# Gate projection with hi and lo weight parts packed in one stationary tile, and the last row block's final normalisation and store cut into two pieces

A Trainium2 kernel in raw Bass, reviewed for correctness before it was run.

## The reference

~~~python
import jax, jax.numpy as jnp
from jax import lax
import numpy as np
D_MODEL = 2048
BATCH = 1
SEQ = 512
DEPTH = 1
W_CONV = D_MODEL // 2
CONV_GROUPS = 8
W_MLSTM = D_MODEL - W_CONV
N_HEADS_M = 4
HEAD_DIM_M = W_MLSTM // N_HEADS_M
CONV_WIDTH = 3
CHUNK = 64
D_FF = 5632
LN_EPS = 1e-5
HEAD_NORM_EPS = 1e-6
N_IN = 3 * W_CONV + 4 * W_MLSTM + 2 * N_HEADS_M
kernel_name = "hybrid_shortconv_mlstm_convffn_deepnorm"
def causal_dwconv(u, w, b=None):
    s = u.shape[1]
    up = jnp.pad(u, ((0, 0), (CONV_WIDTH - 1, 0), (0, 0)))
    y = w[0] * up[:, 0:s]
    for j in range(1, CONV_WIDTH):
        y = y + w[j] * up[:, j:j + s]
    return y if b is None else y + b
def layer_norm(x, g, b):
    xf = x.astype(jnp.float32)
    mu = jnp.mean(xf, axis=-1, keepdims=True)
    var = jnp.mean(jnp.square(xf - mu), axis=-1, keepdims=True)
    y = (xf - mu) * lax.rsqrt(var + LN_EPS) * g.astype(jnp.float32) + b.astype(jnp.float32)
    return y.astype(x.dtype)
def head_layer_norm(h, g):
    mu = jnp.mean(h, axis=-1, keepdims=True)
    var = jnp.mean(jnp.square(h - mu), axis=-1, keepdims=True)
    return (h - mu) * lax.rsqrt(var + HEAD_NORM_EPS) * g.astype(jnp.float32)
def mlstm_chunkwise(q, k, v, i_pre, f_pre):
    f32 = jnp.float32
    bsz, s, nh, dh = q.shape
    nc = s // CHUNK
    def to_chunks(t):
        return t.astype(f32).reshape(bsz, nc, CHUNK, nh, dh).transpose(1, 0, 3, 2, 4)
    def gate_chunks(t):
        return t.astype(f32).reshape(bsz, nc, CHUNK, nh).transpose(1, 0, 3, 2)
    qc = to_chunks(q) * (dh ** -0.5)
    kc = to_chunks(k)
    vc = to_chunks(v)
    ic = gate_chunks(i_pre)
    lfc = gate_chunks(jax.nn.log_sigmoid(f_pre.astype(f32)))
    causal = jnp.tril(jnp.ones((CHUNK, CHUNK), dtype=bool))
    def step(carry, xs):
        c_state, n_state, m_state = carry
        qb, kb, vb, ib, lfb = xs
        bcum = jnp.cumsum(lfb, axis=-1)
        g_tot = bcum[..., -1]
        log_d = bcum[..., :, None] - bcum[..., None, :] + ib[..., None, :]
        log_d = jnp.where(causal, log_d, -jnp.inf)
        inter_log = bcum + m_state[..., None]
        m_t = jnp.maximum(inter_log, jnp.max(log_d, axis=-1))
        d_w = jnp.exp(log_d - m_t[..., None])
        scores = jnp.einsum('bhtd,bhsd->bhts', qb, kb) * d_w
        inter_w = jnp.exp(inter_log - m_t)
        num = (jnp.einsum('bhts,bhse->bhte', scores, vb)
               + inter_w[..., None] * jnp.einsum('bhtd,bhde->bhte', qb, c_state))
        den = jnp.sum(scores, axis=-1) + inter_w * jnp.einsum('bhtd,bhd->bht', qb, n_state)
        h = num / jnp.maximum(jnp.abs(den), jnp.exp(-m_t))[..., None]
        w_log = g_tot[..., None] - bcum + ib
        m_new = jnp.maximum(g_tot + m_state, jnp.max(w_log, axis=-1))
        w = jnp.exp(w_log - m_new[..., None])
        decay = jnp.exp(g_tot + m_state - m_new)
        c_new = decay[..., None, None] * c_state + jnp.einsum('bhs,bhsd,bhse->bhde', w, kb, vb)
        n_new = decay[..., None] * n_state + jnp.einsum('bhs,bhsd->bhd', w, kb)
        return (c_new, n_new, m_new), h
    init = (jnp.zeros((bsz, nh, dh, dh), f32),
            jnp.zeros((bsz, nh, dh), f32),
            jnp.zeros((bsz, nh), f32))
    _, h = lax.scan(step, init, (qc, kc, vc, ic, lfc))
    return h.transpose(1, 0, 3, 2, 4).reshape(bsz, s, nh, dh)
def hybrid_mixer(x, w_in, b_gates, w_sc_conv, mh_gain, w_out):
    bsz, s, _ = x.shape
    proj = jnp.einsum('bsd,dn->bsn', x, w_in)
    splits = [W_CONV, 2 * W_CONV, 3 * W_CONV,
              3 * W_CONV + W_MLSTM, 3 * W_CONV + 2 * W_MLSTM,
              3 * W_CONV + 3 * W_MLSTM, 3 * W_CONV + 4 * W_MLSTM]
    c_b, c_c, c_h, q, k, v, o, gates = jnp.split(proj, splits, axis=-1)
    y_conv = c_b * causal_dwconv(c_c * c_h, w_sc_conv)
    gates = gates + b_gates
    i_pre, f_pre = gates[..., :N_HEADS_M], gates[..., N_HEADS_M:]
    hd = (bsz, s, N_HEADS_M, HEAD_DIM_M)
    h = mlstm_chunkwise(q.reshape(hd), k.reshape(hd), v.reshape(hd), i_pre, f_pre)
    h = head_layer_norm(h, mh_gain.reshape(N_HEADS_M, HEAD_DIM_M))
    h = jax.nn.sigmoid(o.astype(jnp.float32)).reshape(hd) * h
    y_mlstm = h.reshape(bsz, s, W_MLSTM).astype(x.dtype)
    y = jnp.concatenate([y_conv, y_mlstm], axis=-1)
    return jnp.einsum('bsd,de->bse', y, w_out)
def conv_ffn(x, w_up, w_ffn_conv, b_ffn_conv, w_down):
    hid = jnp.einsum('bsd,df->bsf', x, w_up)
    hid = causal_dwconv(hid, w_ffn_conv, b_ffn_conv)
    val, gate = hid[..., :D_FF], hid[..., D_FF:]
    return jnp.einsum('bsf,fd->bsd', jax.nn.silu(gate) * val, w_down)
def setup_inputs(seed: int = 0) -> dict:
    key = jax.random.key(seed)
    ks = jax.random.split(key, 16)
    beta = (8 * DEPTH) ** -0.25
    nrm = jax.random.normal
    x = nrm(ks[0], (BATCH, SEQ, D_MODEL), jnp.float32)
    col_scale = jnp.ones((N_IN,), jnp.float32)
    col_scale = col_scale.at[2 * W_CONV:3 * W_CONV].set(beta)
    col_scale = col_scale.at[3 * W_CONV + 2 * W_MLSTM:3 * W_CONV + 3 * W_MLSTM].set(beta)
    w_in = nrm(ks[1], (DEPTH, D_MODEL, N_IN), jnp.float32) * (D_MODEL ** -0.5) * col_scale
    b_i = 0.1 * nrm(ks[2], (DEPTH, N_HEADS_M), jnp.float32)
    b_f = jnp.linspace(3.0, 6.0, N_HEADS_M, dtype=jnp.float32) + 0.1 * nrm(ks[3], (DEPTH, N_HEADS_M), jnp.float32)
    b_gates = jnp.concatenate([b_i, b_f], axis=-1)
    w_sc_conv = nrm(ks[4], (DEPTH, CONV_WIDTH, W_CONV), jnp.float32) * (CONV_WIDTH ** -0.5)
    mh_gain = 1.0 + 0.02 * nrm(ks[5], (DEPTH, W_MLSTM), jnp.float32)
    w_out = nrm(ks[6], (DEPTH, D_MODEL, D_MODEL), jnp.float32) * (D_MODEL ** -0.5) * beta
    ln1_g = 1.0 + 0.02 * nrm(ks[7], (DEPTH, D_MODEL), jnp.float32)
    ln1_b = 0.02 * nrm(ks[8], (DEPTH, D_MODEL), jnp.float32)
    w_up = nrm(ks[9], (DEPTH, D_MODEL, 2 * D_FF), jnp.float32) * (D_MODEL ** -0.5)
    w_ffn_conv = nrm(ks[10], (DEPTH, CONV_WIDTH, 2 * D_FF), jnp.float32) * (CONV_WIDTH ** -0.5)
    b_ffn_conv = 0.02 * nrm(ks[11], (DEPTH, 2 * D_FF), jnp.float32)
    w_down = nrm(ks[12], (DEPTH, D_FF, D_MODEL), jnp.float32) * (D_FF ** -0.5) * beta
    ln2_g = 1.0 + 0.02 * nrm(ks[13], (DEPTH, D_MODEL), jnp.float32)
    ln2_b = 0.02 * nrm(ks[14], (DEPTH, D_MODEL), jnp.float32)
    return {"x": x, "w_in": w_in, "b_gates": b_gates, "w_sc_conv": w_sc_conv,
            "mh_gain": mh_gain, "w_out": w_out, "ln1_g": ln1_g, "ln1_b": ln1_b,
            "w_up": w_up, "w_ffn_conv": w_ffn_conv, "b_ffn_conv": b_ffn_conv,
            "w_down": w_down, "ln2_g": ln2_g, "ln2_b": ln2_b}
def reference(x, w_in, b_gates, w_sc_conv, mh_gain, w_out, ln1_g, ln1_b,
              w_up, w_ffn_conv, b_ffn_conv, w_down, ln2_g, ln2_b):
    alpha = (2 * DEPTH) ** 0.25
    for l in range(DEPTH):
        mix = hybrid_mixer(x, w_in[l], b_gates[l], w_sc_conv[l], mh_gain[l], w_out[l])
        x = layer_norm(alpha * x + mix, ln1_g[l], ln1_b[l])
        ff = conv_ffn(x, w_up[l], w_ffn_conv[l], b_ffn_conv[l], w_down[l])
        x = layer_norm(alpha * x + ff, ln2_g[l], ln2_b[l])
    return x
_drawn_inputs = setup_inputs
def setup_inputs(seed=0):
    import zlib
    import numpy as np
    out = dict(_drawn_inputs(seed))
    spreads = {}
    factors = {'mh_gain': 21.367,
     'ln1_g': 2.709,
     'ln1_b': 2.721,
     'b_ffn_conv': 6.774,
     'ln2_g': 7.7,
     'ln2_b': 7.74}
    for name, (base, spread) in spreads.items():
        noise = np.random.default_rng([zlib.crc32(name.encode()), seed]).standard_normal(out[name].shape)
        drawn = base * np.exp(spread * noise) if base else spread * noise
        out[name] = __import__('jax').numpy.asarray(drawn.astype(out[name].dtype))
    for name, factor in factors.items():
        out[name] = (out[name] * factor).astype(out[name].dtype)
    return out
~~~

## The kernel before

This version passed the check below.

Parts that the change does not touch are left out, as marked.

~~~python
from contextlib import ExitStack
import concourse.bass as bass
from concourse import mybir
F32 = mybir.dt.float32
F32R = mybir.dt.float32r
ALU = mybir.AluOpType
ACT = mybir.ActivationFunctionType
P = 128
SEQ, D, W_CONV, W_ML, D_FF = 512, 2048, 1024, 1024, 5632
HEADS = 4
HD = W_ML // HEADS
TW = 2048
KD = D // P
NS = SEQ // P
ALPHA = 2.0 ** 0.25
LN_EPS, HEAD_EPS = 1e-5, 1e-6
Q_SCALE = float(HD) ** -0.5
RAW, SPLIT = 3, 2
FCH = 4
GROUPS = D_FF // P // FCH
BODY = 3 * FCH
TAIL = [896, 960, 1024, 1536]
LAST_DOWN = [(0, 2), (1, 2), (0, 3), (1, 3), (2, 2), (2, 3), (3, 2), (3, 3)]
FINISH_AT = [3, 4, 6, 7]
MIX = []
for _pair in range(HEADS // 2):
    MIX += [("v", _pair, q) for q in range(4)] + [("o", _pair, q) for q in range(4)]
    if _pair == 0:
        MIX += [("gates",)]
    MIX += [("qk", 2 * _pair + s, j) for s in range(2) for j in range(4)]
MIX += [("conv", c, j) for c in range(W_CONV // P) for j in range(3)]
N_MIX = len(MIX)
N_OUT = 2 * KD
OUT0 = N_MIX
FF0 = N_MIX + N_OUT
GR0 = FF0 + 2
CONV0 = MIX.index(("conv", 0, 0))
GATES = MIX.index(("gates",))
CONV_PEELED = 2
CONV_LOOP0 = CONV0 + 3 * CONV_PEELED
CONV_TURNS = (W_CONV // P - CONV_PEELED) // 2
assert CONV_LOOP0 % RAW == 0 and FF0 % RAW == 2 and FF0 % SPLIT == 1 and BODY % 6 == 0
LAST_QK = {MIX.index(("qk", h, 3)): h for h in range(HEADS)}
# ... lines 44 to 57 left out
SECOND = [[0, 0, 0, 2, 2, 2, 2, 2], [0, 0, 0, 0, 1, 1, 1, 1]]
WINDOW = window()
LAST_OUT = [2, 3, 0, 4, 1, 5, 6, 7]
B_O, B_S, B_V, B_GATES, B_TURN = 0, 2, 4, 7, 1
X_PARTS = [(0, 1), (1, 2), (2, 4), (4, 8), (8, 12), (12, 16)]
SC_AT = [0, 512, 896, 1152]
SC_W = [SEQ - P * j for j in range(NS)]
SC_ALL = sum(SC_W)
Y_CONV = 4096
G_X0, G_X1, G_T1, G_T2 = Y_CONV, Y_CONV + 768, Y_CONV + 1536, Y_CONV + 2048
HN_AT = Y_CONV + 1792
SC_BUF = Y_CONV + 4096 - SC_ALL
def build(nc, x_t, x_rows, w_mix, w_out, w_up, w_down, b_gates, conv_w, gain, ln1_cols, ffn_conv,
          ln1_rows, ln2_rows, ident_in, head_rows_in, causal_in, out):
    ctx = ExitStack()
    with ctx:
        def sb(name, shape, dt=F32, scope=ctx):
            return scope.enter_context(nc.sbuf_tensor(name, shape, dt))
        def sem(name):
            return ctx.enter_context(nc.semaphore(name))
# ... lines 78 to 118 left out
        ps = ctx.enter_context(nc.psum_tensor("ps", [P, 8, 512], F32))
# ... lines 120 to 123 left out
        y_ml = stream[:, 0:4096].rearrange("p (c e) -> p c e", c=NS)
        y_cv = stream[:, Y_CONV:Y_CONV + 4096].rearrange("p (k t) -> p k t", k=8)
        x_raw = stream[:, :].rearrange("p (k t) -> p k t", k=KD)
        rows = stream[:, :].rearrange("p (c n) -> p c n", c=NS)
        consts_in = sem("consts_in")
        x_in = [sem(f"x_in{i}") for i in range(len(X_PARTS))]
        first_in = [sem(f"first_in{i}") for i in range(4)]
        first_hi, first_lo = sem("first_hi"), sem("first_lo")
        raw_in = [sem(f"raw_in{i}") for i in range(RAW)]
        res_in = [sem(f"res_in{i}") for i in range(2)]
        ln1_in = sem("ln1_in")
        ln2_in = sem("ln2_in")
        x_hi, x_lo = sem("x_hi"), sem("x_lo")
        tile_hi, tile_lo, tile_done = sem("tile_hi"), sem("tile_lo"), sem("tile_done")
        pads = sem("pads")
        gate_dve, gate_act = sem("gate_dve"), sem("gate_act")
        gates_ready, gate_turned, gate_cols_ready = sem("gates_ready"), sem("gate_turned"), sem("gate_cols_ready")
        vp_hi, vp_lo, o_sig = sem("vp_hi"), sem("vp_lo"), sem("o_sig")
        qk_h, qk_l = sem("qk_h"), sem("qk_l")
        g_spread, decay_arg, decay_exp, decay_ready = sem("g_spread"), sem("decay_arg"), sem("decay_exp"), sem("decay_ready")
        scores_done, p_raw, p_h, p_l = sem("scores_done"), sem("p_raw"), sem("p_h"), sem("p_l")
        pv_done, norm_step, head_read = sem("pv_done"), sem("norm_step"), sem("head_read")
        head_var, head_std, y_ready = sem("head_var"), sem("head_std"), sem("y_ready")
        y_turned, ym_h, ym_l = sem("y_turned"), sem("ym_h"), sem("ym_l")
        conv_c, conv_u, conv_step, conv_y = sem("conv_c"), sem("conv_u"), sem("conv_step"), sem("conv_y")
        yc_h, yc_l = sem("yc_h"), sem("yc_l")
        z_ready, ln_step, ln_var, ln_std, zn_ready = sem("z_ready"), sem("ln_step"), sem("ln_var"), sem("ln_std"), sem("zn_ready")
        out_first = sem("out_first")
        x1_turned, x1_full_act, x1_full_dve = sem("x1_turned"), sem("x1_full_act"), sem("x1_full_dve")
        x1_h, x1_lo_pool, x1_lo_dve = sem("x1_h"), sem("x1_lo_pool"), sem("x1_lo_dve")
        rstd_step = sem("rstd_step")
# ... lines 155 to 176 left out
        block = ctx.enter_context(nc.Block())
        def conv_terms(eng, dst, src, pars, step, count):
            eng.tensor_scalar(dst[:, :], src[:, :], pars[2], pars[3], ALU.mult, ALU.add).then_inc(step, 1)
            for lag in (1, 2):
                eng.wait_ge(step, count + lag)
# ... lines 182 to 187 left out
        def _(sp):
            def load(src, n, s):
                if not (isinstance(n, int) and n < RAW):
                    sp.wait_ge(tile_lo, n - RAW + 1)
                sp.dma_start(raw[:, s % RAW, :], src).then_inc(raw_in[s % RAW], 16)
            def load_x(i):
                a, b = X_PARTS[i]
                sp.dma_start(x_raw[:, a:b, :], x_t[a:b].rearrange("k p t -> p k t")).then_inc(x_in[i], 16)
            def load_first(q):
                sp.dma_start(raw[:, 0, 512 * q:512 * q + 512], w_mix[0][:, 512 * q:512 * q + 512]).then_inc(first_in[q], 16)
            load_first(0)
            load_x(0)
# ... lines 200 to 220 left out
            load(w_up[1], FF0 + 1, FF0 + 1)
            def group(i, last):
                for j in range(6 if last else 8):
                    src = w_up[8 * i + 2 + j] if last else w_up[bass.ds(i * 8 + (2 + j), 1)].rearrange("o p n -> (o p) n")
                    load(src, i * BODY + (GR0 + j), GR0 + j)
                for j in range(4):
                    at = (6 if last else 8) + j
                    src = w_down[4 * i + j] if last else w_down[bass.ds(i * 4 + j, 1)].rearrange("o p n -> (o p) n")
                    load(src, i * BODY + (GR0 + at), GR0 + at)
            with sp.Fori(0, GROUPS - 1) as i:
                group(i, False)
            group(GROUPS - 1, True)
            sp.wait_ge(res_ready, NS)
            for r in range(2):
                sp.dma_start(ln_rows[:, r, :], ln2_rows[r].partition_broadcast(P)).then_inc(ln2_in, 16)
            for c in range(NS):
                sp.wait_ge(out_dve, c + 1)
                sp.dma_start(out[c * P:(c + 1) * P, 0:TAIL[c]], rows[:, c, 0:TAIL[c]]).then_inc(stored, 16)
                sp.wait_ge(out_pool, c + 1)
                sp.dma_start(out[c * P:(c + 1) * P, TAIL[c]:D], rows[:, c, TAIL[c]:D]).then_inc(stored, 16)
            sp.wait_ge(stored, 32 * NS)
        @block.gpsimd
        def _(pool):
            pool.memset(v_hi[:, :, :, HD:HD + 2].bitcast(F32), 1.0).then_inc(pads, 1)
            pool.memset(uc[:, 0:2], 0.0).then_inc(pads, 1)
            pool.memset(v_lo[:, :, :, HD:HD + 2].bitcast(F32), 0.0).then_inc(pads, 1)
            pool.memset(eps[:, 0:1], HEAD_EPS).then_inc(pads, 1)
            pool.memset(eps[:, 1:2], LN_EPS).then_inc(pads, 1)
            for dst, src in ((ident[:, :], ident_in), (causal[:, :], causal_in), (bg[:, :], b_gates),
                             (head_rows[:, :, :], head_rows_in), (cw[:, :, :], conv_w), (gain_c[:, :], gain),
                             (ln1_c[:, :, :], ln1_cols), (fc[:, :], ffn_conv)):
                pool.dma_start(dst, src).then_inc(consts_in, 16)
            pool.wait_ge(y_turned, 8)
            pool.dma_start(rows[:, 0:2, :], x_rows[0:2].rearrange("c p n -> p c n")).then_inc(res_in[0], 16)
            pool.wait_ge(yc_l, 8)
            pool.dma_start(rows[:, 2:4, :], x_rows[2:4].rearrange("c p n -> p c n")).then_inc(res_in[1], 16)
            pool.wait_ge(tile_done, FF0)
            for r in range(2):
                pool.dma_start(ln_rows[:, r, :], ln1_rows[r].partition_broadcast(P)).then_inc(ln1_in, 16)
            for m in [*range(KD), *range(KD, 2 * KD, 2)]:
                pool.wait_ge(x1_h, m + 1)
                pool.tensor_tensor(act_lo[:, m // KD, m % KD, :], x1_piece(m), act_hi[:, m // KD, m % KD, :].bitcast(F32),
                                   ALU.subtract).then_inc(x1_lo_pool, 1)
            pool.wait_ge(ln1_in, 32)
            pool.tensor_scalar(ln_rows[:, :, :], ln_rows[:, :, :], ALPHA, None, ALU.mult).then_inc(pool_step, 1)
            pool.wait_ge(x1_turned, KD)
            pool.wait_ge(pool_step, 1)
            for c in range(NS):
                pool.tensor_tensor(rows[:, c, :], rows[:, c, :], ln_rows[:, 0, :], ALU.mult).then_inc(pool_step, 1)
                pool.wait_ge(pool_step, c + 2)
                pool.tensor_tensor(rows[:, c, :], rows[:, c, :], ln_rows[:, 1, :], ALU.add).then_inc(res_ready, 1)
            pool.wait_ge(ln2_in, 32)
            for c in range(NS):
                part = rows[:, c, TAIL[c]:D]
                pool.wait_ge(tail_normed, c + 1)
                pool.tensor_tensor(part, part, ln_rows[:, 0, TAIL[c]:D], ALU.mult).then_inc(tail_step, 1)
                pool.wait_ge(tail_step, c + 1)
                pool.tensor_tensor(part, part, ln_rows[:, 1, TAIL[c]:D], ALU.add).then_inc(out_pool, 1)
        @block.scalar
        def _(act):
            def split(n, s, third):
                act.wait_ge(raw_in[s % RAW], third * 16 + (16 if s % RAW else 0))
                if not (isinstance(n, int) and n < SPLIT):
                    act.wait_ge(tile_done, n - SPLIT + 1)
                act.activation(w_hi[:, s % SPLIT, :], raw[:, s % RAW, :], ACT.Copy).then_inc(tile_hi, 1)
            def split_first(q):
                act.wait_ge(first_in[q], 16)
# ... lines 288 to 295 left out
            def mix_work(n):
                kind = MIX[n]
                h = LAST_QK.get(n)
                if n == GATES:
                    act.wait_ge(gate_dve, 5)
                    act.activation(g_x1[:, 256:768], g_x1[:, 256:768], ACT.Exp, scale=-1.0).then_inc(gate_act, 1)
                    act.wait_ge(gate_act, 1)
                    act.activation(g_x1[:, 256:768], g_x1[:, 256:768], ACT.Ln, bias=1.0).then_inc(gate_act, 1)
                if kind[0] == "v" and kind[2] == 3:
                    act.wait_ge(tile_done, n + 1)
                    if kind[1]:
                        act.wait_ge(pv_done, 2 * NS * kind[1])
# ... lines 308 to 310 left out
                if kind[0] == "o" and kind[2] == 3:
                    act.wait_ge(tile_done, n + 1)
                    for c in range(NS):
                        act.activation(y_ml[:, c, kind[1] * 512:kind[1] * 512 + 512], ps[:, B_O + c, :],
                                       ACT.Sigmoid).then_inc(o_sig, 1)
                if kind[0] == "qk":
                    act.wait_ge(tile_done, n + 1)
                    act.wait_ge(scores_done, NS * kind[1]) if kind[1] else None
                    act.activation(qk_hi[:, kind[2], :], ps[:, B_V + kind[2], :], ACT.Copy).then_inc(qk_h, 1)
# ... lines 320 to 380 left out
            def ln_sqrt(done, first, last):
                act.wait_ge(ln_var, done)
                act.activation(std[:, first:last], mv[:, first:last, 1], ACT.Sqrt, bias=eps[:, 1:2]).then_inc(ln_std, 1)
            for i in range(N_OUT - 1):
                n = OUT0 + i + 2
# ... lines 386 to 388 left out
                if i < 8:
                    act.wait_ge(tile_done, OUT0)
                    act.wait_ge(conv_y, 8)
                    act.activation(act_hi[:, :, i, :], y_cv[:, i, :].rearrange("p (a t) -> p a t", a=2),
# ... lines 393 to 399 left out
            def x1_hi_piece(m):
                wait_x1_full(act, m)
                act.activation(act_hi[:, m // KD, m % KD, :], x1_piece(m), ACT.Copy).then_inc(x1_h, 1)
            for m in range(KD + 1):
                if m == 4:
# ... lines 405 to 416 left out
            def hidden(i, pair):
# ... lines 418 to 420 left out
                if pair == 0:
                    act.wait_ge(tile_done, i * BODY + GR0)
                act.activation(h_hi[:, pair, :], f_prod[:, :], ACT.Copy).then_inc(h_h, 1)
            def group(i, last):
# ... lines 425 to 431 left out
            split(GR0, GR0, GR0 // 3)
            split(GR0 + 1, GR0 + 1, (GR0 + 1) // 3)
            with act.Fori(0, GROUPS - 1) as i:
                group(i, False)
            group(GROUPS - 1, True)
            for c in range(NS):
                ln_sqrt(3 + c, c, c + 1)
                act.wait_ge(tail_bias, c + 1)
                part = rows[:, c, TAIL[c]:D]
                act.activation(part, part, ACT.Identity, bias=nbias[:, c:c + 1],
                               scale=rstd[:, c:c + 1]).then_inc(tail_normed, 1)
        @block.vector
        def _(dve):
            def split(n, s):
                dve.wait_ge(tile_hi, n + 1)
                dve.tensor_tensor(w_lo[:, s % SPLIT, :], raw[:, s % RAW, :], w_hi[:, s % SPLIT, :].bitcast(F32),
                                  ALU.subtract).then_inc(tile_lo, 1)
            def split_first(q):
                dve.wait_ge(first_hi, q + 1)
                at = slice(512 * q, 512 * q + 512)
                dve.tensor_tensor(w_lo[:, 0, at], raw[:, 0, at], w_hi[:, 0, at].bitcast(F32), ALU.subtract).then_inc(first_lo, 1)
            def split_x(k):
                dve.wait_ge(x_hi, k + 1)
                dve.tensor_tensor(act_lo[:, :, k, :], x_raw[:, k, :].rearrange("p (a t) -> p a t", a=2),
                                  act_hi[:, :, k, :].bitcast(F32), ALU.subtract).then_inc(x_lo, 1)
            def doubling(first, last, op, count):
                for s in range(first, last):
                    src, dst = (g_x0, g_x1) if s % 2 == 0 else (g_x1, g_x0)
                    dve.wait_ge(gate_dve, count + s - first)
                    dve.tensor_tensor(dst[:, 256:768], src[:, 256:768], src[:, 256 - 2 ** s:768 - 2 ** s],
                                      op).then_inc(gate_dve, 1)
            def gates_a():
                dve.wait_ge(consts_in, 16 * 8)
                dve.wait_ge(tile_done, GATES + 1)
                dve.tensor_scalar(g_t1, ps[0:HEADS, B_GATES, :], bg[:, 0:1], None, ALU.add).then_inc(gate_dve, 1)
                dve.tensor_copy(g_t2, ps[32:32 + HEADS, B_GATES, :]).then_inc(gate_dve, 1)
                dve.memset(g_x0[:, 0:256], 0.0)
                dve.memset(g_x1[:, 0:256], 0.0).then_inc(gate_dve, 1)
                dve.wait_ge(gate_dve, 2)
                dve.tensor_scalar(g_t2, g_t2, bg[:, 1:2], None, ALU.add).then_inc(gate_dve, 1)
                dve.wait_ge(gate_dve, 4)
                dve.scalar_tensor_tensor(g_x1[:, 256:768], g_t2, -1.0, g_t2, ALU.mult, ALU.max).then_inc(gate_dve, 1)
            def gates_b():
                dve.wait_ge(gate_act, 2)
                dve.scalar_tensor_tensor(g_x0[:, 256:768], g_t2, 0.0, g_x1[:, 256:768], ALU.min,
                                         ALU.subtract).then_inc(gate_dve, 1)
            def gates_mid():
                dve.wait_ge(gate_dve, 15)
                dve.tensor_tensor(g_t1, g_t1, g_x1[:, 256:768], ALU.subtract).then_inc(gate_dve, 1)
                dve.tensor_copy(g_t2, g_x1[:, 256:768]).then_inc(gate_dve, 1)
                dve.wait_ge(gate_dve, 16)
                dve.tensor_copy(g_x0[:, 256:768], g_t1).then_inc(gate_dve, 1)
            def norm_heads(h):
                t = h * 13
                dve.wait_ge(pv_done, NS * (h + 1))
# ... lines 487 to 495 left out
                for c in range(NS):
                    dve.tensor_scalar(hn[:, c, :], ps[:, c, 0:HD], den[:, 3, c:c + 1], None,
                                      ALU.mult).then_inc(head_read, 1)
                for c in range(NS):
                    dve.wait_ge(head_read, NS * h + c + 1)
# ... lines 501 to 505 left out
                dve.wait_ge(head_std, h + 1)
                dve.reciprocal(rstd[:, :], std[:, :]).then_inc(norm_step, 1)
                dve.wait_ge(norm_step, t + 9)
                for c in range(NS):
                    dve.tensor_scalar(hn[:, c, :], hn[:, c, :], mv[:, c, 0:1], rstd[:, c:c + 1], ALU.subtract,
                                      ALU.mult).then_inc(norm_step, 1)
                for c in range(NS):
                    dve.wait_ge(norm_step, t + 10 + c)
                    dve.wait_ge(o_sig, NS * (h // 2 + 1))
                    y = y_ml[:, c, h * HD:(h + 1) * HD]
                    dve.tensor_tensor(y, y, hn[:, c, :], ALU.mult).then_inc(y_ready, 1)
            def mix_work(n):
                kind = MIX[n]
                if n - 1 in LAST_QK:
                    h = LAST_QK[n - 1]
                    dve.wait_ge(decay_ready, h + 1)
                    for j in range(NS):
                        dve.wait_ge(scores_done, NS * h + j + 1)
                        s = sc[:, SC_AT[j]:SC_AT[j] + SC_W[j]]
                        dve.scalar_tensor_tensor(s, ps[:, B_S + j % 2, 0:SC_W[j]], Q_SCALE, s, ALU.mult,
                                                 ALU.mult).then_inc(p_raw, 1)
                if n == GATES:
                    gates_a()
                if kind[0] == "v" and kind[2] == 3:
                    for c in range(NS):
                        dve.wait_ge(vp_hi, NS * kind[1] + c + 1)
                        dve.tensor_tensor(v_lo[:, c, :, 0:HD], ps[:, B_V + c, :].rearrange("p (h e) -> p h e", h=2),
                                          v_hi[:, c, :, 0:HD].bitcast(F32), ALU.subtract).then_inc(vp_lo, 1)
                if n == GATES + 4:
                    dve.wait_ge(gate_turned, 1)
# ... lines 536 to 538 left out
                if kind[0] == "qk":
                    dve.wait_ge(qk_h, 4 * kind[1] + kind[2] + 1)
                    dve.tensor_tensor(qk_lo[:, kind[2], :], ps[:, B_V + kind[2], :],
                                      qk_hi[:, kind[2], :].bitcast(F32), ALU.subtract).then_inc(qk_l, 1)
                h = LAST_QK.get(n)
                if h is not None:
# ... lines 545 to 644 left out
            def ln_norm(c):
                if c % 2 == 0:
                    dve.wait_ge(ln_std, c // 2 + 1)
                    dve.reciprocal(rstd[:, c:c + 2], std[:, c:c + 2]).then_inc(rstd_step, 1)
                    dve.wait_ge(rstd_step, c // 2 + 1)
                dve.tensor_scalar(rows[:, c, :], rows[:, c, :], mv[:, c, 0:1], rstd[:, c:c + 1], ALU.subtract,
                                  ALU.mult).then_inc(zn_ready, 1)
            for i in range(N_OUT):
                n = OUT0 + i + 2
                if i < N_OUT - 2 and i != KD - 1:
                    split(n, n)
                if i < 8:
                    dve.wait_ge(yc_h, i + 1)
                    dve.tensor_tensor(act_lo[:, :, i, :], y_cv[:, i, :].rearrange("p (a t) -> p a t", a=2),
                                      act_hi[:, :, i, :].bitcast(F32), ALU.subtract).then_inc(yc_l, 1)
                if i % KD == KD - 1:
                    half = i // KD
                    dve.wait_ge(res_in[half], 16)
                    for j, b in enumerate(LAST_OUT if half else range(8)):
                        if j == 0:
                            dve.wait_ge(out_first, half + 1)
                        if j == (3 if half else 4):
                            dve.wait_ge(tile_done, OUT0 + i + 1)
                        x = rows[:, 2 * half + b // 4, 512 * (b % 4):512 * (b % 4) + 512]
                        dve.scalar_tensor_tensor(x, x, ALPHA, ps[:, b, :], ALU.mult, ALU.add).then_inc(z_ready, 1)
                        if half == 0 and j == 7:
                            split(OUT0 + KD + 1, OUT0 + KD + 1)
# ... lines 672 to 684 left out
            for k in range(KD + 2):
                m = KD + k
                if k < KD and not full_on_act(m):
                    dve.wait_ge(x1_turned, m // 2 + 1)
                    wait_x1_lo(dve, m - 8)
                    dve.tensor_scalar(x1_piece(m), ps[:, x1_bank(m), m % 2 * 256:m % 2 * 256 + 256], ln1_c[:, 0, k:k + 1],
                                      ln1_c[:, 1, k:k + 1], ALU.mult, ALU.add).then_inc(x1_full_dve, 1)
                if k >= 2 and k % 2:
                    dve.wait_ge(x1_h, m - 1)
                    dve.tensor_tensor(act_lo[:, 1, k - 2, :], x1_piece(m - 2), act_hi[:, 1, k - 2, :].bitcast(F32),
                                      ALU.subtract).then_inc(x1_lo_dve, 1)
            def up_work(i, t, static):
                dst = f_gate if t % 2 else f_val
# ... lines 698 to 706 left out
                elif not static or i or t:
                    dve.wait_ge(prod_ready, i * 4 + t // 2)
                last = conv_terms(dve, dst, ps[:, t % 2, :], pars, ff_step, up * 2)
                last.then_inc(ff_conv, 1)
            def hidden(i, pair):
                dve.wait_ge(silu_done, i * 4 + (pair + 1))
                dve.wait_ge(ff_conv, i * 8 + (2 * pair + 1))
                if not (isinstance(i, int) and i == 0 and pair == 0):
                    dve.wait_ge(h_h, i * 4 + pair)
                dve.tensor_tensor(f_prod[:, :], f_silu[:, :], f_val[:, :], ALU.mult).then_inc(prod_ready, 1)
                dve.wait_ge(prod_ready, i * 4 + (pair + 1))
                dve.wait_ge(h_h, i * 4 + (pair + 1))
                dve.tensor_tensor(h_lo[:, pair, :], f_prod[:, :], h_hi[:, pair, :].bitcast(F32),
                                  ALU.subtract).then_inc(h_l, 1)
            def finish(c):
                part = rows[:, c, 0:TAIL[c]]
                dve.wait_ge(ln_std, 3 + c)
                dve.reciprocal(rstd[:, c:c + 1], std[:, c:c + 1]).then_inc(rstd_step, 1)
                dve.wait_ge(rstd_step, 3 + c)
                dve.scalar_tensor_tensor(nbias[:, c:c + 1], mv[:, c, 0:1], -1.0, rstd[:, c:c + 1], ALU.mult,
                                         ALU.mult).then_inc(tail_bias, 1)
                dve.wait_ge(ln2_in, 32)
                dve.scalar_tensor_tensor(part, part, mv[:, c, 0:1], ln_rows[:, 0, 0:TAIL[c]], ALU.subtract,
                                         ALU.mult).then_inc(gained, 1)
                dve.wait_ge(gained, c + 1)
                dve.scalar_tensor_tensor(part, part, rstd[:, c:c + 1], ln_rows[:, 1, 0:TAIL[c]], ALU.mult,
                                         ALU.add).then_inc(out_dve, 1)
            def down_add(c, q, added, last):
                x = rows[:, c, 512 * q:512 * q + 512]
                dve.tensor_tensor(x, x, ps[:, down_bank(c, q, last), :], ALU.add).then_inc(down_free, 1)
                if last:
                    dve.wait_ge(down_free, added)
                    dve.bn_stats(bstat[:, c, q, :], x).then_inc(ln_step, 1)
            def group(i, last):
                hidden(i, 0)
                for j in range((BODY - 4) if last else BODY):
                    up = (j + 2) % 8
                    is_up = j < (6 if last else 8)
                    if is_up:
                        dve.wait_ge(tile_done, i * BODY + (GR0 + 1 + j))
                        up_work(i if j < 6 else i + 1, up, last)
                        if not (last and j == 5):
# ... lines 749 to 753 left out
                    if not is_up:
# ... lines 755 to 757 left out
                        for c in range(NS):
                            if c < NS - 1:
                                dve.wait_ge(down_done, i * 12 + (3 * q + c + 1))
                            else:
                                dve.wait_ge(tile_done, i * BODY + (GR0 + 1 + j))
                            down_add(c, q, i * 16 + NS + 4 * q + c + 1, last)
                        split(i * BODY + (GR0 + 2 + j), GR0 + j + 2)
                if last:
                    for n, (c, q) in enumerate(LAST_DOWN):
                        dve.wait_ge(down_done, i * 12 + 6 + n + 1)
                        down_add(c, q, i * 16 + NS + 8 + n + 1, last)
                        if q == 3:
                            dve.wait_ge(ln_step, 16 + 8 + n + 1)
                            dve.bn_aggr(mv[:, c, :], bstat[:, c, :, :].rearrange("p a b -> p (a b)")).then_inc(ln_var, 1)
                        if n in FINISH_AT:
                            finish(FINISH_AT.index(n))
            dve.sem_inc(down_free, NS)
            dve.wait_ge(tile_done, FF0 + 1)
            up_work(0, 0, True)
            split(GR0, GR0)
            dve.wait_ge(tile_done, FF0 + 2)
            up_work(0, 1, True)
            split(GR0 + 1, GR0 + 1)
# ... lines 781 to 784 left out
        def _(pe):
            def mm3(dst, a, b, first, last):
                pe.matmul(dst, a[0], b[0], start=first, stop=False)
                pe.matmul(dst, a[0], b[1], start=False, stop=False)
                return pe.matmul(dst, a[1], b[0], start=False, stop=last)
            def w_tile(s, lo, hi):
                return w_hi[:, s % SPLIT, lo:hi], w_lo[:, s % SPLIT, lo:hi]
            def acts(k):
                return act_hi[:, :, k, :], act_lo[:, :, k, :]
            def acts_block(k, c):
                at = P * (c % 2)
                return act_hi[:, c // 2, k, at:at + P], act_lo[:, c // 2, k, at:at + P]
            def bank(b):
                return ps[:, b, :].rearrange("p (a t) -> p a t", a=2)
            def by_features(n, s, b):
                pe.wait_ge(tile_lo, n + 1)
                for k in range(KD):
                    last = mm3(bank(b), w_tile(s, P * k, P * k + P), acts(k), k == 0, k == KD - 1)
                last.then_inc(tile_done, 1)
            def by_positions(n, b, q, left=None):
                if n:
                    pe.wait_ge(tile_lo, n + 1)
                for kk in range(4):
                    k = 4 * q + kk
                    if n == 0:
                        pe.wait_ge(first_lo, kk + 1)
                    if n < 4:
                        pe.wait_ge(x_lo, k + 1)
                    for c in range(NS):
                        if left and k == 0:
                            pe.wait_ge(left[0], left[1] + c)
                        last = mm3(ps[:, b + c, :], acts_block(k, c), w_tile(n, 512 * kk, 512 * kk + 512),
                                   k == 0, k == KD - 1)
                last.then_inc(tile_done, 1)
            def spread_g(h):
                if h == 0:
                    pe.wait_ge(o_sig, NS)
                else:
                    pe.wait_ge(head_read, NS * h)
                    pe.wait_ge(o_sig, NS * (h // 2 + 1))
                pe.matmul(ps[:, B_S, :], head_rows[:, h, :], g_x1[:, 256:768], start=True, stop=True).then_inc(g_spread, 1)
            def scores(h):
                pe.wait_ge(qk_l, 4 * (h + 1))
# ... lines 828 to 859 left out
            def turn_y(m):
                pe.wait_ge(y_ready, 4 * (m // 2 + 1))
                if m < 4:
                    pe.wait_ge(head_read, NS * HEADS)
                    pe.wait_ge(p_l, HEADS)
                else:
                    pe.wait_ge(ym_l, m - 3)
                for c in range(NS):
                    last = pe.transpose(ps[:, m % 4, P * c:P * c + P], y_ml[:, c, P * m:P * m + P], ident[:, :])
                last.then_inc(y_turned, 1)
            def conv_tile(n, s, chunk, part):
                if isinstance(chunk, int) and chunk == 0:
                    pe.wait_ge(qk_l, 13 + part)
                else:
                    pe.wait_ge((conv_c, conv_u, conv_y)[part], chunk)
                by_features(n, s, B_V + part)
            for n in range(CONV_LOOP0):
                kind = MIX[n]
                if kind[0] == "gates":
                    pe.wait_ge(vp_lo, NS)
                    by_features(n, n, B_GATES)
                elif kind[0] == "v":
                    by_positions(n, B_V, kind[2], (qk_l, 8 * kind[1] - 3) if kind[1] else None)
                elif kind[0] == "o":
                    if kind[2] == 0 and kind[1]:
                        pe.wait_ge(head_read, 2 * NS * kind[1])
                    by_positions(n, B_O, kind[2])
                elif kind[0] == "qk":
                    _, h, j = kind
                    if h % 2 == 0:
                        pe.wait_ge(vp_lo, NS * (h // 2 + 1))
                        if B_V + j == B_GATES:
                            pe.wait_ge(gate_dve, 2)
                    else:
                        pe.wait_ge(qk_l, 4 * (h - 1) + j + 1)
                    by_features(n, n, B_V + j)
# ... lines 896 to 914 left out
            for i in range(N_OUT):
                n, half, k = OUT0 + i, i // KD, i % KD
                pe.wait_ge(tile_lo, n + 1)
                if i == 0:
                    pe.wait_ge(ym_l, 8)
                if 8 <= i < KD:
                    pe.wait_ge(yc_l, k - 7)
                for b in range(8):
# ... lines 923 to 929 left out
                    if i % KD == KD - 1 and b == 3:
                        last.then_inc(out_first, 1)
                last.then_inc(tile_done, 1)
            for what, m in WINDOW:
                half, k = m // KD, m % KD
# ... lines 935 to 953 left out
                else:
                    if m == 0:
                        pe.wait_ge(tile_lo, FF0 + what + 1)
                        pe.wait_ge(z_ready, 8 + LAST_OUT.index(what) + 1)
                    wait_x1_lo(pe, m)
                    last = mm3(ps[:, what, 256 * half:256 * half + 256], w_tile(FF0 + what, P * k, P * k + P),
                               (act_hi[:, half, k, :], act_lo[:, half, k, :]), k == 0, k == KD - 1)
                    if m == 2 * KD - 1:
                        last.then_inc(tile_done, 1)
            def down_product(s, c, f, b):
                return mm3(ps[:, b, :], (h_hi[:, f, P * c:P * c + P], h_lo[:, f, P * c:P * c + P]),
                           w_tile(s, 512 * f, 512 * f + 512), f == 0, f == FCH - 1)
            def group(i, last_group):
# ... lines 967 to 971 left out
                for q in range(2 if last_group else 4):
                    j = ups + q
                    pe.wait_ge(tile_lo, i * BODY + (GR0 + j + 1))
                    if q == 0:
                        pe.wait_ge(h_l, i * 4 + (3 if last_group else 4))
# ... lines 977 to 979 left out
                    for c, f in order:
# ... lines 981 to 985 left out
                        if f == FCH - 1:
                            last.then_inc(down_done if c < NS - 1 else tile_done, 1)
                if last_group:
                    for c, q in LAST_DOWN:
                        pe.wait_ge(tile_lo, i * BODY + (GR0 + ups + q + 1))
                        if q == 2:
                            pe.wait_ge(down_free, i * 16 + (4 * q + c + 1))
# ... lines 993 to 1000 left out
_SHAPES = [("x_t", (KD, P, SEQ)), ("x_rows", (NS, P, D)), ("w_mix", (N_MIX, P, TW)), ("w_out", (D, D)),
# ... lines 1002 to 1005 left out
def kernel(**inputs):
    import numpy as np
    import concourse.bacc as bacc
    from concourse.bass_utils import run_bass_kernel_spmd
    a = {k: np.asarray(v) for k, v in inputs.items()}
    f32 = np.float32
    def by_feature_tile(w):
        return w.reshape(KD, P, P).transpose(1, 0, 2).reshape(P, TW)
    def by_position_tile(w):
        return w.reshape(4, P, 512).transpose(1, 0, 2).reshape(P, TW)
    w_in = a["w_in"][0]
    at = {"b": 0, "c": W_CONV, "h": 2 * W_CONV, "q": 3 * W_CONV, "k": 3 * W_CONV + W_ML,
          "v": 3 * W_CONV + 2 * W_ML, "o": 3 * W_CONV + 3 * W_ML, "g": 3 * W_CONV + 4 * W_ML}
    mix = np.zeros((N_MIX, P, TW), f32)
    for n, kind in enumerate(MIX):
        if kind[0] == "gates":
            w = np.zeros((D, P), f32)
            w[:, 0:HEADS] = w_in[:, at["g"]:at["g"] + HEADS]
            w[:, 32:32 + HEADS] = w_in[:, at["g"] + HEADS:at["g"] + 2 * HEADS]
            mix[n] = by_feature_tile(w)
        elif kind[0] in ("v", "o"):
            c = at[kind[0]] + kind[1] * 512
            mix[n] = by_position_tile(w_in[kind[2] * 512:kind[2] * 512 + 512, c:c + 512])
        else:
            c = at["qk"[kind[2] // 2]] + kind[1] * HD + kind[2] % 2 * P if kind[0] == "qk" \
                else at["chb"[kind[2]]] + kind[1] * P
            mix[n] = by_feature_tile(w_in[:, c:c + P])
    nf = D_FF // P
    w_up = a["w_up"][0].reshape(KD, P, 2, nf, P).transpose(3, 2, 1, 0, 4).reshape(2 * nf, P, TW)
    w_down = a["w_down"][0].reshape(GROUPS, FCH, P, 4, 512).transpose(0, 3, 2, 1, 4).reshape(nf, P, TW)
    pars = np.concatenate([a["w_ffn_conv"][0], a["b_ffn_conv"]], 0)
    ffn_conv = pars.reshape(4, 2, nf, P).transpose(3, 2, 1, 0).reshape(P, 2 * nf * 4)
    head_rows = np.zeros((HEADS, HEADS, P), f32)
    for h in range(HEADS):
# ... lines 1040 to 1057 left out
    for name, shape in _SHAPES:
        given[name] = np.ascontiguousarray(arrays[name])
        assert given[name].shape == shape, name
        args.append(nc.dram_tensor(name, shape, F32, kind="ExternalInput").ap())
    out = nc.dram_tensor("out", (SEQ, D), F32, kind="ExternalOutput").ap()
# ... lines 1063 to 1066 left out
~~~

## The change

The gate tile uses only eight of its 128 weight columns, so the host now repeats the gate weights at columns 64 and 96. The vector engine replaces that upper half of `w_hi` with the low-order remainder, and the tensor engine then needs two matmuls per k instead of three. The two partial results land in separate partition groups of one PSUM bank and are added while the gate biases are applied. At the end of the kernel, `TAIL_PARTS` splits the last block's vector-engine share in two, so its first store can start while the second part is still being computed.

~~~diff
--- before.py
+++ after.py
@@ -19,8 +19,9 @@
 FCH = 4
 GROUPS = D_FF // P // FCH
 BODY = 3 * FCH
 TAIL = [896, 960, 1024, 1536]
+TAIL_PARTS = [(0, 0, TAIL[0]), (1, 0, TAIL[1]), (2, 0, TAIL[2]), (3, 0, 896), (3, 896, TAIL[3])]
 LAST_DOWN = [(0, 2), (1, 2), (0, 3), (1, 3), (2, 2), (2, 3), (3, 2), (3, 3)]
 FINISH_AT = [3, 4, 6, 7]
 MIX = []
 for _pair in range(HEADS // 2):
@@ -135,9 +136,9 @@
         ln2_in = sem("ln2_in")
         x_hi, x_lo = sem("x_hi"), sem("x_lo")
         tile_hi, tile_lo, tile_done = sem("tile_hi"), sem("tile_lo"), sem("tile_done")
         pads = sem("pads")
-        gate_dve, gate_act = sem("gate_dve"), sem("gate_act")
+        gate_lo, gate_dve, gate_act = sem("gate_lo"), sem("gate_dve"), sem("gate_act")
         gates_ready, gate_turned, gate_cols_ready = sem("gates_ready"), sem("gate_turned"), sem("gate_cols_ready")
         vp_hi, vp_lo, o_sig = sem("vp_hi"), sem("vp_lo"), sem("o_sig")
         qk_h, qk_l = sem("qk_h"), sem("qk_l")
         g_spread, decay_arg, decay_exp, decay_ready = sem("g_spread"), sem("decay_arg"), sem("decay_exp"), sem("decay_ready")
@@ -232,14 +233,18 @@
             group(GROUPS - 1, True)
             sp.wait_ge(res_ready, NS)
             for r in range(2):
                 sp.dma_start(ln_rows[:, r, :], ln2_rows[r].partition_broadcast(P)).then_inc(ln2_in, 16)
-            for c in range(NS):
-                sp.wait_ge(out_dve, c + 1)
-                sp.dma_start(out[c * P:(c + 1) * P, 0:TAIL[c]], rows[:, c, 0:TAIL[c]]).then_inc(stored, 16)
-                sp.wait_ge(out_pool, c + 1)
-                sp.dma_start(out[c * P:(c + 1) * P, TAIL[c]:D], rows[:, c, TAIL[c]:D]).then_inc(stored, 16)
-            sp.wait_ge(stored, 32 * NS)
+            for n, (c, a, b) in enumerate(TAIL_PARTS):
+                if c == NS - 1 and b == TAIL[c]:
+                    sp.wait_ge(out_pool, NS)
+                    sp.dma_start(out[c * P:(c + 1) * P, b:D], rows[:, c, b:D]).then_inc(stored, 16)
+                sp.wait_ge(out_dve, n + 1)
+                sp.dma_start(out[c * P:(c + 1) * P, a:b], rows[:, c, a:b]).then_inc(stored, 16)
+                if c < NS - 1:
+                    sp.wait_ge(out_pool, c + 1)
+                    sp.dma_start(out[c * P:(c + 1) * P, b:D], rows[:, c, b:D]).then_inc(stored, 16)
+            sp.wait_ge(stored, 16 * (len(TAIL_PARTS) + NS))
         @block.gpsimd
         def _(pool):
             pool.memset(v_hi[:, :, :, HD:HD + 2].bitcast(F32), 1.0).then_inc(pads, 1)
             pool.memset(uc[:, 0:2], 0.0).then_inc(pads, 1)
@@ -443,8 +448,13 @@
         @block.vector
         def _(dve):
             def split(n, s):
                 dve.wait_ge(tile_hi, n + 1)
+                if isinstance(n, int) and n == GATES:
+                    both, src = (w[:, slot, :].rearrange("p (k n) -> p k n", k=KD)[:, :, P // 2:P]
+                                 for w, slot in ((w_hi, s % SPLIT), (raw, s % RAW)))
+                    dve.tensor_tensor(both, src, both.bitcast(F32), ALU.subtract).then_inc(tile_lo, 1)
+                    return
                 dve.tensor_tensor(w_lo[:, s % SPLIT, :], raw[:, s % RAW, :], w_hi[:, s % SPLIT, :].bitcast(F32),
                                   ALU.subtract).then_inc(tile_lo, 1)
             def split_first(q):
                 dve.wait_ge(first_hi, q + 1)
@@ -462,14 +472,18 @@
                                       op).then_inc(gate_dve, 1)
             def gates_a():
                 dve.wait_ge(consts_in, 16 * 8)
                 dve.wait_ge(tile_done, GATES + 1)
-                dve.tensor_scalar(g_t1, ps[0:HEADS, B_GATES, :], bg[:, 0:1], None, ALU.add).then_inc(gate_dve, 1)
+                dve.tensor_copy(g_x0[:, 256:768], ps[64:64 + HEADS, B_GATES, :]).then_inc(gate_lo, 1)
+                dve.tensor_copy(g_x1[:, 256:768], ps[96:96 + HEADS, B_GATES, :]).then_inc(gate_lo, 1)
+                dve.wait_ge(gate_lo, 2)
+                dve.scalar_tensor_tensor(g_t1, ps[0:HEADS, B_GATES, :], bg[:, 0:1], g_x0[:, 256:768], ALU.add,
+                                         ALU.add).then_inc(gate_dve, 1)
                 dve.tensor_copy(g_t2, ps[32:32 + HEADS, B_GATES, :]).then_inc(gate_dve, 1)
                 dve.memset(g_x0[:, 0:256], 0.0)
                 dve.memset(g_x1[:, 0:256], 0.0).then_inc(gate_dve, 1)
                 dve.wait_ge(gate_dve, 2)
-                dve.tensor_scalar(g_t2, g_t2, bg[:, 1:2], None, ALU.add).then_inc(gate_dve, 1)
+                dve.scalar_tensor_tensor(g_t2, g_t2, bg[:, 1:2], g_x1[:, 256:768], ALU.add, ALU.add).then_inc(gate_dve, 1)
                 dve.wait_ge(gate_dve, 4)
                 dve.scalar_tensor_tensor(g_x1[:, 256:768], g_t2, -1.0, g_t2, ALU.mult, ALU.max).then_inc(gate_dve, 1)
             def gates_b():
                 dve.wait_ge(gate_act, 2)
@@ -718,20 +732,23 @@
                 dve.wait_ge(h_h, i * 4 + (pair + 1))
                 dve.tensor_tensor(h_lo[:, pair, :], f_prod[:, :], h_hi[:, pair, :].bitcast(F32),
                                   ALU.subtract).then_inc(h_l, 1)
             def finish(c):
-                part = rows[:, c, 0:TAIL[c]]
                 dve.wait_ge(ln_std, 3 + c)
                 dve.reciprocal(rstd[:, c:c + 1], std[:, c:c + 1]).then_inc(rstd_step, 1)
                 dve.wait_ge(rstd_step, 3 + c)
                 dve.scalar_tensor_tensor(nbias[:, c:c + 1], mv[:, c, 0:1], -1.0, rstd[:, c:c + 1], ALU.mult,
                                          ALU.mult).then_inc(tail_bias, 1)
                 dve.wait_ge(ln2_in, 32)
-                dve.scalar_tensor_tensor(part, part, mv[:, c, 0:1], ln_rows[:, 0, 0:TAIL[c]], ALU.subtract,
-                                         ALU.mult).then_inc(gained, 1)
-                dve.wait_ge(gained, c + 1)
-                dve.scalar_tensor_tensor(part, part, rstd[:, c:c + 1], ln_rows[:, 1, 0:TAIL[c]], ALU.mult,
-                                         ALU.add).then_inc(out_dve, 1)
+                for n, (block_, a, b) in enumerate(TAIL_PARTS):
+                    if block_ != c:
+                        continue
+                    part = rows[:, c, a:b]
+                    dve.scalar_tensor_tensor(part, part, mv[:, c, 0:1], ln_rows[:, 0, a:b], ALU.subtract,
+                                             ALU.mult).then_inc(gained, 1)
+                    dve.wait_ge(gained, n + 1)
+                    dve.scalar_tensor_tensor(part, part, rstd[:, c:c + 1], ln_rows[:, 1, a:b], ALU.mult,
+                                             ALU.add).then_inc(out_dve, 1)
             def down_add(c, q, added, last):
                 x = rows[:, c, 512 * q:512 * q + 512]
                 dve.tensor_tensor(x, x, ps[:, down_bank(c, q, last), :], ALU.add).then_inc(down_free, 1)
                 if last:
@@ -799,8 +816,15 @@
             def by_features(n, s, b):
                 pe.wait_ge(tile_lo, n + 1)
                 for k in range(KD):
                     last = mm3(bank(b), w_tile(s, P * k, P * k + P), acts(k), k == 0, k == KD - 1)
+                last.then_inc(tile_done, 1)
+            def gates(n):
+                pe.wait_ge(tile_lo, n + 1)
+                for k in range(KD):
+                    w = w_hi[:, n % SPLIT, P * k:P * k + P]
+                    pe.matmul(bank(B_GATES), w, act_hi[:, :, k, :], start=k == 0, stop=False)
+                    last = pe.matmul(bank(B_GATES), w, act_lo[:, :, k, :], start=False, stop=k == KD - 1)
                 last.then_inc(tile_done, 1)
             def by_positions(n, b, q, left=None):
                 if n:
                     pe.wait_ge(tile_lo, n + 1)
@@ -876,9 +900,9 @@
             for n in range(CONV_LOOP0):
                 kind = MIX[n]
                 if kind[0] == "gates":
                     pe.wait_ge(vp_lo, NS)
-                    by_features(n, n, B_GATES)
+                    gates(n)
                 elif kind[0] == "v":
                     by_positions(n, B_V, kind[2], (qk_l, 8 * kind[1] - 3) if kind[1] else None)
                 elif kind[0] == "o":
                     if kind[2] == 0 and kind[1]:
@@ -1019,10 +1043,11 @@
     mix = np.zeros((N_MIX, P, TW), f32)
     for n, kind in enumerate(MIX):
         if kind[0] == "gates":
             w = np.zeros((D, P), f32)
-            w[:, 0:HEADS] = w_in[:, at["g"]:at["g"] + HEADS]
-            w[:, 32:32 + HEADS] = w_in[:, at["g"] + HEADS:at["g"] + 2 * HEADS]
+            for c in range(4):
+                g = at["g"] + c % 2 * HEADS
+                w[:, 32 * c:32 * c + HEADS] = w_in[:, g:g + HEADS]
             mix[n] = by_feature_tile(w)
         elif kind[0] in ("v", "o"):
             c = at[kind[0]] + kind[1] * 512
             mix[n] = by_position_tile(w_in[kind[2] * 512:kind[2] * 512 + 512, c:c + 512])
~~~

## The check

The check is the build for the chip, then a run in the instruction-level simulator with its race detector on. The run must end, and the outputs must be finite and agree with the reference within bounds. The ways it can end:

A. it passes
B. a data race: two accesses to the same memory (SBUF, PSUM or DRAM) that nothing orders, a PSUM bank conflict among them
C. a semaphore race: a wait that different increments can meet, or an increment or clear that is not ordered with a wait and can change what the wait sees
D. deadlock or hang: instructions wait on each other for ever, whether the build finds the cycle, the simulator stops, or the run times out
E. NaN or inf turns up in an output or on the way
F. wrong values: finite, but they differ from the reference by more than the check allows
G. a read of memory that was never written or still holds another tile's data, or an access out of bounds
H. the build refuses the kernel: no space, an operand or instruction that the hardware rules do not allow, or a check of the builder such as low-precision accumulation
I. the chip stops the program with an error

## The review, before the run

**Packed gate tile, host to PE.** `GATES` is 8, after four "v" and four "o" tiles. The host writes i weights at columns 0 and 64 and f weights at 32 and 96. `by_feature_tile` keeps each k as a run of 128 columns, so the vector engine's `[:, :, P // 2:P]` view covers columns 64 to 127 of every k. The instruction is `tensor_tensor(both, src, both.bitcast(F32), ALU.subtract)`, which is raw minus hi in the same order as the ordinary split. Input and output coincide element for element, so the in-place form is safe. The output is still the F32R view, as for `w_lo`.

With `w` holding hi below and lo above, `gates(n)` gives hi·x_hi + hi·x_lo on partitions 0 and 32, and lo·x_hi + lo·x_lo on 64 and 96. Their sum is the old three-term product plus the lo·lo term. `start` is set only on the first of 32 matmuls and `stop` only on the last. Each matmul writes one full bank, 512 columns.

**Ordering on `w_hi`, which now has a second writer.** ACT fills slot 0. DVE waits `tile_hi, n + 1` and overwrites half. PE waits `tile_lo, n + 1`. ACT refills the slot for tile 10 only after `tile_done` reaches 9, which the gate tile's last matmul provides. The early `return` still increments `tile_lo` once, so SP's reuse of `raw` and all later counts are unchanged. `w_lo` slot 0 is not rewritten for this tile, but `gates` never reads it.

**PSUM bank 7.** PE waits `vp_lo, NS` before the gate tile. The next writer is the qk tile with j = 3, which waits `gate_dve, 2`. The two new copies from `ps[64:68]` and `ps[96:100]` precede `dve.wait_ge(gate_lo, 2)`, and only after that wait can `gate_dve` rise. The value 2 therefore still means all four reads of the bank are finished.

**Scratch `g_x0` and `g_x1`.** They lie in `stream` from 4096 up, over `x_raw`. DVE has passed all `x_hi` waits and `tile_done` 9, so the x data is dead. The copies write 256:768 and the memsets write 0:256, so they are disjoint. `g_x1` is read by the f-bias instruction and overwritten by the absolute value only after `gate_dve, 4`. `g_x0` is overwritten in `gates_b`, which waits on ACT, which waited `gate_dve, 5`.

**`gate_dve` count.** It is still i sum 1, f copy 2, memset 3, f sum 4, absolute value 5. ACT's wait for 5 and the later waits for 15 and 16 keep their meaning.

**Operand rules.** The i sum has one PSUM tensor input, one SBUF tensor and a pointer scalar. The Trainium skill's "PSUM — Partial Sum Buffer" allows a vector instruction at most one PSUM tensor input, so this is legal. The f sum has two SBUF tensors, both starting at partition 0. Reading four partitions from 64 or 96 into partition 0 follows the earlier copy from 32.

**Tail, DVE.** Parts run in order n = 0 to 4, so `gained` and `out_dve` reach n + 1 after part n. Block 3 covers 0:896 and 896:1536, exactly `TAIL[3]`. ACT and Pool still own 1536:2048.

**Tail, SP.** Blocks 0 to 2 issue two stores each. Part 3 waits `out_dve` 4 and stores 0:896. Part 4 waits `out_pool` 4, stores 1536:2048, waits `out_dve` 5 and stores 896:1536. That is nine stores, 144 increments, and the final wait is 16·(5+4) = 144. The early store reads bytes disjoint from the part DVE is still writing. No new wait closes a cycle, since neither Pool nor DVE waits on these stores.

**Numerics and memory.** The spare gate columns are zero and every PSUM partition of the bank is written. One more semaphore is taken from the 256 on the core, of which some are reserved.

**Least trusted place:** the in-place half-overwrite of `w_hi`. It relies on DVE's unseen top-level loop passing `n` as a plain integer for tile 8. `mix_work(n)` indexes `MIX[n]` in Python over the same range, which supports that.

Chances: A 93%, B 2%, C 1%, D 1%, E 0.5%, F 1%, G 0.5%, H 1%, I 0%.

Forecast: A.

## The result

The version passed the check.

## Which parts matter

Each of these was run through the same check:

- the change without its part at lines 447 to 466 (from `dve.tensor_tensor(w_lo[:, s % SPLIT, :], raw[:, s % RAW, :], w_hi[:, s`) of the kernel before: gave wrong values ("output 0 (1, 512, 2048): relative error 2.542e-01 (under 2e-2 is asked for); farthest at (0, 374, 1791): -14.01210880279541 for -0.1892530769109726")

## Why

**The packed gate tile.** The host writes the i weights at columns 0 and 64 and the f weights at 32 and 96 of each k. The vector engine then overwrites columns 64 to 127 of `w_hi` with `raw` minus `w_hi`, through the `P // 2:P` view of every k. In `gates(n)` one stationary tile multiplies `act_hi` and then `act_lo`. Partitions 0 and 32 collect hi·(x_hi + x_lo), and 64 and 96 collect lo·(x_hi + x_lo). Their sum is the former three products plus the small lo·lo term.

**The slot's second writer.** The vector engine waits `tile_hi, n + 1`, and the tensor engine waits `tile_lo, n + 1`. ACT may refill slot 0 for tile 10 only at `tile_done` 9, which the gate tile's last matmul supplies. The early `return` comes after `.then_inc(tile_lo, 1)`. Without that increment `tile_lo` would be one short from this tile on, and the tensor engine's wait for 9 could be met, if at all, by a later tile's split alone.

**Bank 7.** Before the gate tile the tensor engine waits `pe.wait_ge(vp_lo, NS)`. The next writer, the qk tile with j = 3, waits `pe.wait_ge(gate_dve, 2)`. The two new copies count on `gate_lo`, and `dve.wait_ge(gate_lo, 2)` stands before the first `gate_dve` increment. So `gate_dve` 2 still means that all four reads of the bank are done. Had the copies counted on `gate_dve`, the value 2 would have come before partitions 0 and 32 were read, and every later wait on that semaphore (4, 5, 15 and 16 among them) would have come two increments early.

**Scratch.** By the constants, `g_x0` 256:768 is stream columns 4352 to 4864, and `g_x1` 256:768 is 5120 to 5632. `g_t1` starts at 5632 and `g_t2` at 6144, so the new copies touch neither. The absolute value overwrites `g_x1` only after `dve.wait_ge(gate_dve, 4)`, that is, after the f sum has read it.

**The tail.** `gained` and `out_dve` rise once per part and are waited for as `n + 1`. With the old `c + 1`, the last part would have waited for 4, a value already reached by the part before it, and its second instruction would have lost its order after the first. There are nine stores, so `stored` ends at 144, and the final wait is 16·(5 + 4) = 144. The old 128 could have been met with one store's worth of increments still missing. ACT and Pool keep 1536:2048, and both wait on `tail_bias` or what follows it, which the vector engine raises before any part of the same block.

**The run with a part left out.** Dropping lines 447 to 466 gave a relative error of 2.542e-01. By the diff's line numbers, that range holds the special case in `split` and the first replaced line of `gates_a`, with its two copies. The f sum, five lines further on, would keep its new form and read `g_x1[:, 256:768]`. With no copy, those columns would hold what was there before. By the layout that is part of `x_raw` at k = 10, written and finite, added to the forget gate. The low part of both gate weights would be lost as well.

This run shows that the rest of the change does not pass without the part left out, and the passing run shows that the whole meets the check. The failing run does not say how much of the error comes from stale scratch and how much from the missing remainder. Whether the gates need the low part to pass is open. No run isolates the tail, and none shows whether either edit saves time.

## On a chip

The split relies on `w_hi` and `act_hi` holding exactly the rounded F32R values that the tensor engine multiplies; that a chip rounds as the simulator does rests on nothing shown. By the Trainium skill's "VectorE: DVE Perf Modes", the documented vector hang needs two SBUF inputs in different quadrants; the in-place subtraction has both at partition 0. The f sum reads `g_t2` and `g_x1`, whose start partitions are set in lines left out, but `gates_b` read the same two together before the change, so the change adds no new pairing of that kind.

## The review in hindsight

The forecast was right. The deciding step was the bank 7 count: the two copies precede `dve.wait_ge(gate_lo, 2)`, "and only after that wait can `gate_dve` rise". With the number of `gate_dve` increments unchanged, that keeps the old waits on `gate_dve` at their meaning. The arithmetic on nine stores and 144 increments closed the tail in the same way.

The place named as least trusted, the in-place overwrite of `w_hi`, lies in the part whose removal gave wrong values. That run also removes the two copies, however, so it does not show the overwrite to be the sensitive spot by itself.

One step could have been firmer. The review says the scratch lies over dead `x_raw` and checks 256:768 against 0:256 of the same buffers, but does not work out the column ranges of `g_x0`, `g_x1`, `g_t1` and `g_t2` against each other. The constants give them: 4352 to 4864, 5120 to 5632, then 5632 and 6144 as starts.

## What to carry to other kernels

When new reads of a bank are added ahead of an existing count, check that they finish before the count that frees the bank; here a separate semaphore, waited for before the first old increment, kept the old waits true. When a loop is cut into more parts, recount every semaphore that rises per part, the final total included. Code that adds a scratch operand depends on the write that fills it: with a part holding that write left out, the run here ended in finite wrong values and no error. When a part left out covers several edits at once, do not credit one of them with the whole effect.
